# Rescheduled start-up phase and first FFN pass, boundary pooling fix-up on GpSimd, and DMA transposes of the hidden state for later macro-tiles

A Trainium2 kernel in raw Bass for eight cores, reviewed for correctness before it was run.

## The reference

~~~python
import math
import jax, jax.numpy as jnp
from jax import lax
import numpy as np
D_MODEL = 1024
BATCH = 32
SEQ = 2048
DEPTH = 1
MIX_WIDTH = D_MODEL
POOL_WIDTH = MIX_WIDTH // 2
POOL_WINDOWS = (2, 4, 8, 16)
POOL_GROUPS = len(POOL_WINDOWS)
POOL_CH = POOL_WIDTH // POOL_GROUPS
SGU_WIDTH = MIX_WIDTH - POOL_WIDTH
SGU_HEADS = 4
SGU_HD = SGU_WIDTH // SGU_HEADS
CHUNK = 128
IN_COLS = POOL_WIDTH + 2 * SGU_WIDTH
D_FF = int(math.ceil((8 * D_MODEL / 3) / 256) * 256)
LN_EPS = 1e-5
DEEPNORM_ALPHA = float((2.0 * DEPTH) ** 0.25)
DEEPNORM_BETA = float((8.0 * DEPTH) ** -0.25)
kernel_name = "hybrid_pool_sgu_deepnorm_layer"
def layer_norm(x, g, b):
    xf = x.astype(jnp.float32)
    mu = jnp.mean(xf, axis=-1, keepdims=True)
    var = jnp.mean(jnp.square(xf - mu), axis=-1, keepdims=True)
    out = (xf - mu) * lax.rsqrt(var + LN_EPS)
    return (out * g.astype(jnp.float32) + b.astype(jnp.float32)).astype(x.dtype)
def causal_multiscale_pool(xp):
    S = xp.shape[1]
    xf = xp.astype(jnp.float32)
    cs0 = jnp.pad(jnp.cumsum(xf, axis=1), ((0, 0), (1, 0), (0, 0)))
    pos = jnp.arange(1, S + 1, dtype=jnp.int32)
    outs = []
    for g, w in enumerate(POOL_WINDOWS):
        sl = slice(g * POOL_CH, (g + 1) * POOL_CH)
        c = cs0[..., sl]
        lower = jnp.pad(c, ((0, 0), (w - 1, 0), (0, 0)))[:, :S]
        cnt = jnp.minimum(pos, w).astype(jnp.float32)[None, :, None]
        outs.append((c[:, 1:] - lower) / cnt - xf[..., sl])
    return jnp.stack(outs, axis=2)
def spatial_gating(z, ln_g, ln_b, w_s, b_s):
    B, S, _ = z.shape
    u, v = z[..., :SGU_WIDTH], z[..., SGU_WIDTH:]
    v = layer_norm(v, ln_g, ln_b)
    v = v.reshape(B, S // CHUNK, CHUNK, SGU_HEADS, SGU_HD)
    mask = jnp.tril(jnp.ones((CHUNK, CHUNK), dtype=w_s.dtype))
    ws = w_s * mask[None]
    mixed = jnp.einsum('hts,bnshd->bnthd', ws, v)
    mixed = mixed + jnp.transpose(b_s)[None, None, :, :, None]
    return u * mixed.reshape(B, S, SGU_WIDTH)
def swiglu_ffn(h, w_gate_up, w_down):
    gu = jnp.einsum('bsd,df->bsf', h, w_gate_up)
    gate, up = gu[..., :D_FF], gu[..., D_FF:]
    return jnp.einsum('bsf,fd->bsd', jax.nn.silu(gate) * up, w_down)
def setup_inputs(seed: int = 0) -> dict:
    key = jax.random.key(seed)
    ks = jax.random.split(key, 16)
    f32 = jnp.float32
    def nrm(k, shape, scale):
        return jax.random.normal(k, shape, f32) * scale
    return {
        "x": jax.random.normal(ks[0], (BATCH, SEQ, D_MODEL), f32),
        "w_in": nrm(ks[1], (DEPTH, D_MODEL, IN_COLS), D_MODEL ** -0.5),
        "pool_w": nrm(ks[2], (DEPTH, POOL_GROUPS, POOL_CH, POOL_CH), POOL_CH ** -0.5),
        "pool_scale": 1.0 + nrm(ks[3], (DEPTH, POOL_WIDTH), 0.1),
        "sgu_ln_g": 1.0 + nrm(ks[4], (DEPTH, SGU_WIDTH), 0.01),
        "sgu_ln_b": nrm(ks[5], (DEPTH, SGU_WIDTH), 0.01),
        "sgu_w": nrm(ks[6], (DEPTH, SGU_HEADS, CHUNK, CHUNK), CHUNK ** -0.5),
        "sgu_b": 1.0 + nrm(ks[7], (DEPTH, SGU_HEADS, CHUNK), 0.01),
        "w_out": nrm(ks[8], (DEPTH, MIX_WIDTH, D_MODEL), MIX_WIDTH ** -0.5 * DEEPNORM_BETA),
        "ln1_g": 1.0 + nrm(ks[9], (DEPTH, D_MODEL), 0.01),
        "ln1_b": nrm(ks[10], (DEPTH, D_MODEL), 0.01),
        "w_gate_up": nrm(ks[11], (DEPTH, D_MODEL, 2 * D_FF), D_MODEL ** -0.5),
        "w_down": nrm(ks[12], (DEPTH, D_FF, D_MODEL), D_FF ** -0.5 * DEEPNORM_BETA),
        "ln2_g": 1.0 + nrm(ks[13], (DEPTH, D_MODEL), 0.01),
        "ln2_b": nrm(ks[14], (DEPTH, D_MODEL), 0.01),
    }
def reference(x, w_in, pool_w, pool_scale, sgu_ln_g, sgu_ln_b, sgu_w, sgu_b,
              w_out, ln1_g, ln1_b, w_gate_up, w_down, ln2_g, ln2_b):
    B, S, _ = x.shape
    alpha = jnp.asarray(DEEPNORM_ALPHA, dtype=x.dtype)
    for l in range(DEPTH):
        proj = jnp.einsum('bsd,dc->bsc', x, w_in[l])
        xp = proj[..., :POOL_WIDTH]
        zg = jax.nn.gelu(proj[..., POOL_WIDTH:], approximate=False)
        pooled = causal_multiscale_pool(xp)
        pool_out = jnp.einsum('bsgc,gcd->bsgd', pooled, pool_w[l].astype(jnp.float32))
        pool_out = (pool_out.reshape(B, S, POOL_WIDTH) * pool_scale[l]).astype(x.dtype)
        sgu_out = spatial_gating(zg, sgu_ln_g[l], sgu_ln_b[l], sgu_w[l], sgu_b[l])
        mix = jnp.concatenate([pool_out, sgu_out], axis=-1)
        mix = jnp.einsum('bsc,cd->bsd', mix, w_out[l])
        h = layer_norm(alpha * x + mix, ln1_g[l], ln1_b[l])
        x = layer_norm(alpha * h + swiglu_ffn(h, w_gate_up[l], w_down[l]), ln2_g[l], ln2_b[l])
    return x
~~~

## The kernel before

This version passed the check below.

Parts that the change does not touch are left out, as marked.

~~~python
import numpy as np
from contextlib import ExitStack
import concourse.bass as bass
import concourse.mybir as mybir
from concourse.bass_utils import run_bass_kernel_spmd
F32 = mybir.dt.float32
BF16 = mybir.dt.bfloat16
AF = mybir.ActivationFunctionType
ALU = mybir.AluOpType
N_CORES = 8
D = 1024
SEQ = 2048
TOK = 4 * SEQ
NBLK = TOK // 128
NMT = NBLK // 4
DFF = 2816
NJ = DFF // 128
IN_COLS = 1536
ALPHA = float(2.0 ** 0.25)
EPS = 1e-5
WINDOWS = (2, 4, 8, 16)
H_RING = 8
DN_GROUPS = (4, 4, 4, 4, 4, 2)
class Sched:
    ENGS = ("pe", "act", "dve", "pool", "sp")
# ... lines 26 to 35 left out
    def _need(self, eng, tok, raw, strict):
# ... lines 37 to 41 left out
        return tok
    def _deps(self, eng, reads, writes, strict=False):
        toks = []
        for b in reads:
# ... lines 46 to 48 left out
        for b in writes:
            t = self.last_write.get(b)
            if t is not None and self._need(eng, t, False, strict):
                toks.append(t)
            for t in self.reads.get(b, ()):
                if self._need(eng, t, False, strict):
                    toks.append(t)
        best = {}
# ... lines 57 to 65 left out
    def _commit(self, tok, reads, writes):
        for b in reads:
            self.reads.setdefault(b, []).append(tok)
        for b in writes:
            self.last_write[b] = tok
            self.reads[b] = []
    def task(self, eng, fn, reads=(), writes=(), excl=()):
        reads = list(reads) + list(excl)
        writes = list(writes) + list(excl)
        self._emit_waits(eng, self._deps(eng, reads, writes))
        self.count[eng] += 1
        tok = (self.eng_sems[eng], self.count[eng], eng, False)
        self.prog[eng].append(("op", fn, self.eng_sems[eng], 1))
        self._commit(tok, reads, writes)
        return tok
    def dma(self, q, out, in_, reads=(), writes=()):
        waits = self._deps(q, reads, writes, strict=True)
        i = self.dma_rr[q]
        self.dma_rr[q] = (i + 1) % len(self.dma_sems[q])
        sem = self.dma_sems[q][i]
        prev = self.dma_cnt[q][i]
        if prev > 0 and self.waited[q].get(id(sem), 0) < prev:
            waits.append((sem, prev))
        self._emit_waits(q, waits)
        self.dma_cnt[q][i] = prev + 16
        tok = (sem, prev + 16, None, True)
        def fn(e, out=out, in_=in_):
            return e.dma_start(out=out, in_=in_)
        self.prog[q].append(("op", fn, sem, 16))
        self._commit(tok, reads, writes)
        return tok
    def final_wait(self, eng, toks):
        best = {}
        for sem, val, prod, is_dma in toks:
            k = id(sem)
            if k not in best or best[k][1] < val:
                best[k] = (sem, val)
        self._emit_waits(eng, list(best.values()))
    def run(self, eng, handle):
        for item in self.prog[eng]:
            if item[0] == "wait":
                handle.wait_ge(item[1], item[2])
            else:
                item[1](handle).then_inc(item[2], item[3])
def build_nc():
    nc = bass.Bass("TRN2", target_bir_lowering=False)
    def din(name, shape):
        return nc.dram_tensor(name, list(shape), F32, kind="ExternalInput").ap()
# ... lines 114 to 116 left out
    wu_d = din("wu", [128, 8, 512])
    wpT_d = din("wpT", [128, 4, 1024])
    poolw_d = din("pool_w", [128, 4, 128])
    scaleB_d = din("scaleB", [128, 512])
# ... lines 121 to 134 left out
    out_d = nc.dram_tensor("out", [TOK, D], F32, kind="ExternalOutput").ap()
    scr_gu = nc.dram_tensor("scr_gu", [NJ, 128, 8, 256], BF16, kind="Internal").ap()
    scr_dn = nc.dram_tensor("scr_dn", [2, 6, 128, 4, 512], BF16, kind="Internal").ap()
    with ExitStack() as es:
        def sb(name, shape, dt):
            return es.enter_context(nc.sbuf_tensor("sb_" + name, list(shape), dt))
# ... lines 141 to 150 left out
        sbT = sb("sbT", [128, 4], F32)
        ones = sb("ones", [128, 128], BF16)
        bias = sb("bias", [128, 4, 128], F32)
        icf = sb("icf", [128, 4, 16], F32)
        ident = sb("ident", [128, 128], BF16)
        LR = 16
        lnst = sb("lnst", [128, LR, 16], F32)
        mhalf = sb("mhalf", [128, 1], F32)
        lnz = sb("lnz", [128, 24], F32)
        xT = sb("xT", [128, 8, 512], BF16)
        gvr = sb("gvr", [128, 2, 512], F32)
        vh = sb("vh", [128, 4, 512], BF16)
        xp = sb("xp", [128, 4, 528], F32)
        pA = sb("pA", [128, 528], F32)
        pB = sb("pB", [128, 528], F32)
        pC = sb("pC", [128, 16], F32)
        t1r = sb("t1r", [128, 2, 512], F32)
        gur = sb("gur", [128, 2, 512], F32)
        mixT = sb("mixT", [128, 8, 512], BF16)
        hr = sb("hr", [128, H_RING, D], F32)
        HB = 4
        hbr = sb("hbr", [128, HB, D], BF16)
        hT = sb("hT", [128, 8, 512], BF16)
        SIL = 2
        silr = sb("silr", [128, SIL, 512], F32)
        aT = sb("aT", [128, NJ, 512], BF16)
        RING = 7
        ring = sb("ring", [128, RING, 2048], BF16)
        ps = es.enter_context(nc.psum_tensor("ps", [128, 8, 512], F32))
        eng_sems = {e: es.enter_context(nc.semaphore("sem_" + e)) for e in Sched.ENGS}
        dma_sems = {q: [es.enter_context(nc.semaphore(f"dsem_{q}{i}")) for i in range(n_)]
                    for q, n_ in (("sp", 8), ("pool", 32))}
        S = Sched(eng_sems, dma_sems)
        from collections import deque
        free_banks = deque(range(8))
        def bank():
            b = free_banks.popleft()
            free_banks.append(b)
            return b
        def bank_hold():
            return free_banks.popleft()
        def bank_release(b):
            free_banks.append(b)
        def bn(b):
            return f"psb{b}"
        ln_ctr = [0]
        def ln_new():
            r = ln_ctr[0] % LR
            ln_ctr[0] += 1
            return r
        def ln_stats(r, c, src, name):
            S.task("dve", lambda v: v.bn_stats(out=lnst[:, r, 6 * c:6 * c + 6], in_=src),
                   reads=[name], writes=[f"lnst{r}_{c}"])
        def ln_fin(r, nch):
            S.task("dve", lambda v: v.bn_aggr(out=lnst[:, r, 12:14],
                                              in_=lnst[:, r, 0:6 * nch].rearrange("p (c s) -> p c s", s=6)),
                   reads=[f"lnst{r}_{c}" for c in range(nch)], writes=[f"lnmv{r}"])
            S.task("dve", lambda v: v.tensor_scalar(out=lnst[:, r, 14:15], in0=lnst[:, r, 13:14], scalar1=EPS,
                                                    scalar2=None, op0=ALU.add),
                   reads=[f"lnmv{r}"], writes=[f"lnve{r}"])
            S.task("pool", lambda g: g.tensor_tensor(out=lnst[:, r, 15:16], in0=lnst[:, r, 14:15], in1=mhalf[:],
                                                     op=ALU.pow),
                   reads=[f"lnve{r}", "mhalf"], writes=[f"lnrs{r}"])
        def ln_apply(r, src, gB_, bB_, name, gname, bname):
            S.task("dve", lambda v: v.scalar_tensor_tensor(out=src, in0=src, scalar=lnst[:, r, 12:13], in1=gB_,
                                                           op0=ALU.subtract, op1=ALU.mult),
                   reads=[name, f"lnmv{r}", gname], writes=[name])
# ... lines 218 to 220 left out
        def load_xT(mt, k0=0, k1=8):
            if mt < NMT:
                S.dma("pool", xT[:, k0:k1, :], xT_d[mt, :, k0:k1, :],
                      writes=[f"xT{k // 2}" for k in range(k0, k1, 2)])
        def load_x(gb, q="sp"):
            if gb < NBLK:
                s = gb % H_RING
                S.dma(q, hr[:, s, :], x_d[gb * 128:(gb + 1) * 128, :], writes=[f"h{s}"])
        NG = len(DN_GROUPS)
        chunks = [(half, kg) for half in range(2) for kg in range(NG)]
        NS = NJ + len(chunks)
# ... lines 232 to 240 left out
        def from_f32(mt, i):
            return mt == 0 or (mt == 1 and i % 2 == 0)
        def issue_to(n):
            while issued[0] < min(n, NMT * NS):
                mt, i = divmod(issued[0], NS)
                s = issued[0] % RING
                slot_of[mt, i] = s
                dst, src, kept = ring_ap(i, s)
                if from_f32(mt, i):
                    S.dma("pool", dst, src, writes=[f"ring{s}"])
                else:
                    S.dma("sp", dst, kept, reads=[f"scr{i}"], writes=[f"ring{s}"])
                issued[0] += 1
        def keep(mt, i):
            if (mt == 0 and i % 2) or (mt == 1 and i % 2 == 0):
                s = slot_of[mt, i]
                src, _, kept = ring_ap(i, s)
                S.dma("sp", kept, src, reads=[f"ring{s}"], writes=[f"scr{i}"])
        wpT_sb = aT[:, 0:8, :].rearrange("p a k -> p (a k)").rearrange("p (g k) -> p g k", g=4)
        XT = [f"xT{q}" for q in range(4)]
        WV = [f"wv{q}" for q in range(4)]
        WU = ["wu0", "wu1"]
        WO = [f"wout{q}" for q in range(4)]
        def staging(i):
            lo = 9 + 2 * i
            return (aT[:, lo:lo + 2, :].rearrange("p a t -> p (a t)").bitcast(F32), [f"aT{lo}", f"aT{lo + 1}"])
        def gv_buf(mt, b):
            if mt == 0 and b >= 2:
                return staging(b - 2)
            return gvr[:, b % 2, :], [f"gv{b % 2}"]
        def gu_buf(mt, h):
            if mt == 0 and h >= 2:
                return staging(h)
            return gur[:, h % 2, :], [f"gu{h % 2}"]
        tri = aT[:, 21, :].bitcast(F32)[:, 0:128]
        pw_ap, pw_n = staging(4)
        sc_ap, sc_n = staging(5)
        OUT_K = (3, 2, 1, 0, 4, 5, 6, 7)
        def prologue():
            S.task("pool", lambda g: g.memset(mhalf[:], -0.5), writes=["mhalf"])
            for q in range(4):
                load_xT(0, 2 * q, 2 * q + 2)
                S.dma("pool", wv[:, 2 * q:2 * q + 2, :], wv_d[:, 2 * q:2 * q + 2, :], writes=[f"wv{q}"])
            S.task("pool", lambda g: g.memset(ones[:], 1.0), writes=["ones"])
            for g in range(4):
                S.task("pool", lambda e, g=g: e.memset(xp[:, g, 0:16], 0.0), writes=[f"xp{g}"])
            S.dma("pool", pw_ap.rearrange("p (g d) -> p g d", g=4), poolw_d, writes=pw_n)
            S.dma("pool", sc_ap, scaleB_d, writes=sc_n)
            S.dma("pool", wpT_sb, wpT_d, writes=[f"aT{i}" for i in range(8)])
            S.dma("pool", t1r[:, 0, :].rearrange("p (h t) -> p h t", h=4), swT_d, writes=["t10"])
            S.dma("pool", tri, triu_d, writes=["aT21"])
            S.dma("pool", t1r[:, 1, :].rearrange("p (h t) -> p h t", h=4), bsB_d, writes=["t11"])
            S.dma("pool", sgT[:], sgT_d, writes=["sgT"])
            S.dma("pool", sbT[:], sbT_d, writes=["sbT"])
            S.dma("pool", icf[:], icf_d, writes=["icf"])
            for q in range(2):
                S.dma("pool", wu[:, 4 * q:4 * q + 4, :], wu_d[:, 4 * q:4 * q + 4, :], writes=[f"wu{q}"])
            for q in (1, 0, 2, 3):
                S.dma("pool", wout[:, 2 * q:2 * q + 2, :], wout_d[:, 2 * q:2 * q + 2, :], writes=[f"wout{q}"])
            S.dma("pool", ident[:], ident_d, writes=["ident"])
            for gb in range(2):
                load_x(gb, "pool")
            S.dma("pool", g1B[:], g1B_d, writes=["g1B"])
            S.dma("pool", b1B[:], b1B_d, writes=["b1B"])
            for gb in range(2, 4):
                load_x(gb, "pool")
            S.task("act", lambda a: a.activation(out=pC[:, 0:1], in_=mhalf[:], func=AF.Gelu),
                   reads=["mhalf"], writes=["pC"])
        def v_first():
            bks = [bank() for _ in range(4)]
            for q in range(4):
                for b in range(4):
                    def f(t, q=q, b=b):
                        for k in range(2 * q, 2 * q + 2):
                            ins = t.matmul(ps[:, bks[b], :], lhsT=xT[:, k, b * 128:(b + 1) * 128], rhs=wv[:, k, :],
                                           start=(k == 0), stop=(k == 7))
                        return ins
                    S.task("pe", f, reads=[XT[q], WV[q]], writes=[bn(bks[b])] if q else (),
                           excl=() if q else [bn(bks[b])])
            return bks
        def u_first():
            bks = [bank() for _ in range(4)]
            for q in range(2):
                for h in range(4):
                    def f(t, q=q, h=h):
# ... lines 326 to 328 left out
                        return ins
                    S.task("pe", f, reads=XT + [WU[q]], writes=[bn(bks[h])] if q else (),
                           excl=() if q else [bn(bks[h])])
            return bks
        def mask_sgu():
            S.task("dve", lambda v: v.tensor_tensor(out=wsT[:], in0=t1r[:, 0, :].rearrange("p (h t) -> p h t", h=4),
                                                    in1=tri.unsqueeze(1).to_broadcast([128, 4, 128]),
                                                    op=ALU.mult),
                   reads=["t10", "aT21"], writes=["wsT"])
        def fold_sgu():
            b = bank()
            S.task("pe", lambda t: t.matmul(ps[:, b, :], lhsT=ones[:], rhs=wsT[:].rearrange("p h t -> p (h t)"),
                                            start=True, stop=True),
                   reads=["ones", "wsT"], excl=[bn(b)])
            for h in range(4):
                S.task("dve", lambda v, h=h: v.scalar_tensor_tensor(
                    out=bias[:, h, :], in0=ps[:, b, h * 128:(h + 1) * 128], scalar=sbT[:, h:h + 1],
                    in1=t1r[:, 1, h * 128:(h + 1) * 128], op0=ALU.mult, op1=ALU.add),
                    reads=["sbT", "t11"], excl=[bn(b)], writes=["bias"])
        def scale_pool():
            S.task("dve", lambda v: v.tensor_tensor(out=aT[:, 8, :], in0=pw_ap, in1=sc_ap, op=ALU.mult),
                   reads=pw_n + sc_n, writes=["aT8"])
# ... lines 351 to 380 left out
        psum_ctr = [0]
        def rest(c):
            return None, lambda: c["rest"](), 0
        def it_v(mt, b, bk0=None, early=False):
            c = ctx.setdefault(("v", mt, b), {})
            c["bk"] = bk0
            def pe():
# ... lines 388 to 393 left out
                S.task("pe", f, reads=XT + WV, excl=[bn(bk)])
            def post():
                bk = c["bk"]
                ap, names = gv_buf(mt, b)
# ... lines 398 to 407 left out
            return (pe if bk0 is None else None), post, 1
        def it_vn(mt, b):
            c = ctx.setdefault(("v", mt, b), {})
            def post():
                r = c["r"]
                ap, names = gv_buf(mt, b)
# ... lines 414 to 417 left out
        def it_p(mt, g, early=False):
# ... lines 419 to 422 left out
            def pe():
# ... lines 424 to 429 left out
                S.task("pe", f, reads=XT + [f"wp{k}" for k in range(8)], excl=[bn(bk)])
            def post():
                bk = c["bk"]
                if first and mt:
                    S.task("pool", lambda e: e.memset(xp[:, g, 0:16], 0.0), writes=[xn])
                elif mt:
                    S.task("act", lambda a: a.activation(out=xp[:, g, 0:16], in_=xp[:, g, 512:528], func=AF.Copy),
                           reads=[xn], writes=[xn])
                S.task("act", lambda a: a.activation(out=xp[:, g, 16:528], in_=ps[:, bk, :], func=AF.Copy),
                       reads=[xn], excl=[bn(bk)], writes=[xn])
                if not early:
                    windows()
            def windows():
                src, sn = xp[:, g, :], xn
                step, todo = 1, []
                while step < w:
                    todo.append(step)
                    step *= 2
                for i, st in enumerate(todo):
                    lo = 17 - w + sum(todo[:i + 1])
                    dst, dn = ((pA, "pA"), (pB, "pB"))[psum_ctr[0] % 2]
                    psum_ctr[0] += 1
                    S.task("dve", lambda v, src=src, dst=dst, lo=lo, st=st: v.tensor_tensor(
                        out=dst[:, lo:528], in0=src[:, lo:528], in1=src[:, lo - st:528 - st], op=ALU.add),
                        reads=[sn], writes=[dn])
                    src, sn = dst, dn
                S.task("dve", lambda v, src=src: v.scalar_tensor_tensor(
                    out=mixT[:, g, :], in0=src[:, 16:528], scalar=1.0 / w, in1=xp[:, g, 16:528],
                    op0=ALU.mult, op1=ALU.subtract), reads=[sn, xn], writes=[f"mix{g}"])
                if first:
                    S.task("dve", lambda v, src=src: v.tensor_tensor(out=pC[:], in0=src[:, 16:32],
                                                                     in1=icf[:, g, :], op=ALU.mult),
                           reads=[sn, "icf"], writes=["pC"])
                    S.task("dve", lambda v: v.tensor_tensor(out=mixT[:, g, 0:16], in0=pC[:], in1=xp[:, g, 16:32],
                                                            op=ALU.subtract),
                           reads=["pC", xn], writes=[f"mix{g}"])
            c["rest"] = windows
            return pe, post, 1
        def it_s(mt, h):
            c = {}
            def pe():
                bk = c["bk"] = bank()
                def f(t):
                    for b in range(4):
                        ins = t.matmul(ps[:, bk, b * 128:(b + 1) * 128], lhsT=vh[:, b, h * 128:(h + 1) * 128],
                                       rhs=wsT[:, h, :], start=True, stop=True)
                    return ins
                S.task("pe", f, reads=["vh0", "vh1", "vh2", "vh3", "wsT"], excl=[bn(bk)])
            def post():
                bk, s2 = c["bk"], h % 2
                S.task("dve", lambda v: v.scalar_tensor_tensor(
                    out=t1r[:, s2, :].rearrange("p (b t) -> p b t", b=4),
                    in0=ps[:, bk, :].rearrange("p (b t) -> p b t", b=4), scalar=sgT[:, h:h + 1],
                    in1=bias[:, h, :].unsqueeze(1).to_broadcast([128, 4, 128]), op0=ALU.mult, op1=ALU.add),
                    reads=["sgT", "bias"], excl=[bn(bk)], writes=[f"t1{s2}"])
            return pe, post, 1
        def it_u(mt, h, bk0=None, early=False):
            c = ctx.setdefault(("u", mt, h), {})
            c["bk"] = bk0
            def pe():
# ... lines 490 to 495 left out
                S.task("pe", f, reads=XT + WU, excl=[bn(bk)])
            def post():
                bk = c["bk"]
                ap, names = gu_buf(mt, h)
# ... lines 500 to 503 left out
                if h == 3 and mt:
                    load_xT(mt + 1)
            def mix():
                ap, names = gu_buf(mt, h)
                S.task("dve", lambda v: v.tensor_tensor(out=mixT[:, 4 + h, :], in0=t1r[:, h % 2, :], in1=ap,
# ... lines 509 to 511 left out
            return (pe if bk0 is None else None), post, 1
        def it_o(mt, b, done=False):
            gb = mt * 4 + b
            hs = gb % H_RING
            c = ctx.setdefault(("o", gb), {})
            def pe():
# ... lines 518 to 524 left out
                S.task("pe", f, reads=[f"mix{k}" for k in range(8)] + WO, excl=[bn(b_) for b_ in bks])
            def post():
                r = c["r"] = ln_new()
                for n_, b_ in enumerate(c["bk"]):
                    z = hr[:, hs, n_ * 512:(n_ + 1) * 512]
                    S.task("dve", lambda v, z=z, b_=b_: v.scalar_tensor_tensor(
                        out=z, in0=z, scalar=ALPHA, in1=ps[:, b_, :], op0=ALU.mult, op1=ALU.add),
                        reads=[f"h{hs}"], excl=[bn(b_)], writes=[f"h{hs}"])
                    ln_stats(r, n_, z, f"h{hs}")
                ln_fin(r, 2)
            return (None if done else pe), post, 2
        def it_on(mt, b):
            gb = mt * 4 + b
            hs, hb = gb % H_RING, gb % HB
            c = ctx.setdefault(("o", gb), {})
            def post():
                ln_apply(c["r"], hr[:, hs, :], g1B[:], b1B[:], f"h{hs}", "g1B", "b1B")
                S.task("act", lambda a: a.activation(out=hbr[:, hb, :], in_=hr[:, hs, :], func=AF.Copy),
                       reads=[f"h{hs}"], writes=[f"hb{hb}"])
            return None, post, 0
        def it_t(mt, b):
            hb = (mt * 4 + b) % HB
            c = {}
            def pe():
                bk = c["bk"] = bank()
                pv = ps[:, bk, :].bitcast(BF16)
                def f(t):
                    for k in range(8):
                        ins = t.transpose(pv[:, k * 128:(k + 1) * 128], hbr[:, hb, k * 128:(k + 1) * 128], ident[:])
                    return ins
                S.task("pe", f, reads=[f"hb{hb}", "ident"], excl=[bn(bk)])
            def post():
                bk = c["bk"]
                S.task("act", lambda a: a.activation(
                    out=hT[:, :, b * 128:(b + 1) * 128],
                    in_=ps[:, bk, :].bitcast(BF16).rearrange("p (k t) -> p k t", k=8), func=AF.Copy),
                    excl=[bn(bk)], writes=[f"hT{b}"])
            return pe, post, 1
        sil_ctr = [0]
        out_toks = []
        def it_gu(j, s):
            c = {}
            def pe():
                bg, bu = bank(), bank()
                c["b"] = (bg, bu)
                def f_gu(t):
                    for k in range(8):
                        ins = t.matmul(ps[:, bg, :], lhsT=ring[:, s, 256 * k:256 * k + 128], rhs=hT[:, k, :],
                                       start=(k == 0), stop=(k == 7))
                    for k in range(8):
                        ins = t.matmul(ps[:, bu, :], lhsT=ring[:, s, 256 * k + 128:256 * k + 256], rhs=hT[:, k, :],
                                       start=(k == 0), stop=(k == 7))
                    return ins
                S.task("pe", f_gu, reads=[f"ring{s}", "hT0", "hT1", "hT2", "hT3"], excl=[bn(bg), bn(bu)])
            def post():
                bg, bu = c["b"]
                q = sil_ctr[0] % SIL
                sil_ctr[0] += 1
                S.task("act", lambda a: a.activation(out=silr[:, q, :], in_=ps[:, bg, :], func=AF.Tanh, scale=0.5),
                       excl=[bn(bg)], writes=[f"sil{q}"])
                S.task("dve", lambda v: v.scalar_tensor_tensor(out=silr[:, q, :], in0=silr[:, q, :], scalar=1.0,
                                                               in1=ps[:, bg, :], op0=ALU.add, op1=ALU.mult),
                       reads=[f"sil{q}"], excl=[bn(bg)], writes=[f"sil{q}"])
                S.task("dve", lambda v: v.scalar_tensor_tensor(out=aT[:, j, :], in0=silr[:, q, :], scalar=0.5,
                                                               in1=ps[:, bu, :], op0=ALU.mult, op1=ALU.mult),
                       reads=[f"sil{q}"], excl=[bn(bu)], writes=[f"aT{j}"])
            return pe, post, 2
        def it_ln2(mt, b, r):
            gb = mt * 4 + b
            hs = gb % H_RING
            def post():
                ln_apply(r, hr[:, hs, :], g2B[:], b2B[:], f"h{hs}", "g2B", "b2B")
                out_toks.append(S.dma("sp", out_d[gb * 128:(gb + 1) * 128, :], hr[:, hs, :], reads=[f"h{hs}"]))
            return None, post, 0
        def run_slot(parts):
            pending = []
            used = 0
            for pe, post, nb in parts:
                if pe is not None:
                    if used + nb > len(free_banks):
                        for p in pending:
                            p()
                        pending.clear()
                        used = 0
                    pe()
                    used += nb
                if post is not None:
                    pending.append(post)
            for p in pending:
                p()
        def plan(mt, ln2):
            fill = [[] for _ in range(NS)]
            for b, it in enumerate(ln2):
                fill[1 + 2 * b].append(it)
            m = mt + 1
            if m < NMT:
                if mt == 0:
                    V = [ctx["v", 1, b] for b in range(2)]
                    fill[0] += [rest(V[0]), rest(V[1])]
                    fill[1] += [it_vn(1, 0), it_v(1, 2)]
                    fill[2] += [it_vn(1, 1), it_v(1, 3)]
                    fill[3] += [it_vn(1, 2)]
                    fill[4] += [it_vn(1, 3)]
                    for i, g in enumerate((3, 2, 1, 0)):
                        fill[i].append(rest(ctx["p", 1, g]))
                    for h in range(4):
                        fill[5 + h] += [it_s(1, h)] + ([rest(ctx["u", 1, h])] if h < 2 else [it_u(1, h)])
                    for n_, d_ in (("g2B", (g2B, g2B_d)), ("b2B", (b2B, b2B_d))):
                        fill[NJ + 4].append((None, lambda n_=n_, d_=d_: S.dma("sp", d_[0][:], d_[1], writes=[n_]), 0))
                else:
                    for b in range(4):
                        fill[b].append(it_v(m, b))
                        fill[b + 1].insert(0, it_vn(m, b))
                    for i, g in enumerate((3, 2, 1, 0)):
                        fill[4 + i].append(it_p(m, g))
                    for h in range(4):
                        fill[8 + h].append(it_s(m, h))
                        fill[8 + h].append(it_u(m, h))
                o0 = 13 if mt else 10
                for b in range(4):
                    fill[o0 - 4 + 2 * b].append((None, lambda gb=m * 4 + b: load_x(gb), 0))
                    fill[o0 + 2 * b].append(it_o(m, b))
                    fill[o0 + 1 + 2 * b].insert(0, it_on(m, b))
                for b, s in enumerate((1, 2, 3, 8)):
                    fill[NJ + s].append(it_t(m, b))
            return fill
        def ffn(mt, ln2):
            fill = plan(mt, ln2)
            for j in range(NJ):
                issue_to(mt * NS + j + RING - 1)
                run_slot(fill[j] + [it_gu(j, slot_of[mt, j])])
                keep(mt, j)
            bd = None
            rs = [ln_new() for _ in range(4)]
            last = mt == NMT - 1
            for c, (half, kg) in enumerate(chunks[:NG] if last else chunks):
                issue_to(mt * NS + NJ + c + RING - 1)
                if kg == 0:
# ... lines 663 to 665 left out
                def pe(s=s, kg=kg, bd=bd, nk=nk):
                    def f_dn(t):
                        for kk in range(nk):
                            k = 4 * kg + kk
                            for b in range(4):
                                ins = t.matmul(ps[:, bd[b], :], lhsT=aT[:, k, b * 128:(b + 1) * 128],
                                               rhs=ring[:, s, 512 * kk:512 * kk + 512], start=(k == 0), stop=(k == NJ - 1))
                        return ins
                    banks = [bn(b_) for b_ in bd]
                    S.task("pe", f_dn, reads=[f"ring{s}"] + [f"aT{4 * kg + kk}" for kk in range(nk)],
                           writes=banks if kg else (), excl=() if kg else banks)
                post = None
                if kg == NG - 1:
                    def post(bd=bd, half=half):
                        for b in range(4):
                            hs = (mt * 4 + b) % H_RING
# ... lines 682 to 703 left out
        def ffn_end(mt, rs):
# ... lines 705 to 719 left out
            def add(b, c0, c1, bk):
# ... lines 721 to 725 left out
                return z, f"h{hs}"
            def center(r, src, name):
                S.task("dve", lambda v: v.scalar_tensor_tensor(out=src, in0=src, scalar=lnst[:, r, 12:13], in1=g2B[:],
                                                               op0=ALU.subtract, op1=ALU.mult),
# ... lines 730 to 738 left out
            for b in range(4):
# ... lines 740 to 742 left out
                elif b < 3:
                    down(b, 0, 512, bks[b], range(NG), True)
                else:
                    down(b, 0, 256, bks[3], range(NG), True)
                    down(b, 256, 512, bks[4], range(NG), True)
            for b in range(3):
                z, name = add(b, 0, 512, bks[b])
# ... lines 750 to 757 left out
            for q in range(2):
                z3, name3 = add(3, 256 * q, 256 * q + 256, bks[3 + q])
                S.task("dve", lambda v, q=q, z3=z3: v.bn_stats(out=lnz[:, 12 + 6 * q:18 + 6 * q], in_=z3),
                       reads=[name3], writes=[f"lnz{2 + q}"])
                if q == 0:
                    finish(rs[2], mt * 4 + 2, name, [(0, D)])
            S.task("dve", lambda v: v.bn_aggr(out=lnst[:, r, 12:14], in_=lnz[:].rearrange("p (c s) -> p c s", s=6)),
                   reads=[f"lnz{q}" for q in range(4)], writes=[f"lnmv{r}"])
            S.task("dve", lambda v: v.tensor_scalar(out=lnst[:, r, 14:15], in0=lnst[:, r, 13:14], scalar1=EPS,
                                                    scalar2=None, op0=ALU.add),
                   reads=[f"lnmv{r}"], writes=[f"lnve{r}"])
            S.task("pool", lambda g: g.tensor_tensor(out=lnst[:, r, 15:16], in0=lnst[:, r, 14:15], in1=mhalf[:],
                                                     op=ALU.pow),
                   reads=[f"lnve{r}", "mhalf"], writes=[f"lnrs{r}"])
            center(r, hr[:, gb % H_RING, :], name3)
            finish(r, gb, name3, [(0, 512), (512, D)])
        prologue()
        bks = v_first()
        for b in range(4):
            run_slot([it_v(0, b, bks[b])])
            if b:
                run_slot([it_vn(0, b - 1)])
        run_slot([it_vn(0, 3)])
        scale_pool()
        fold_pool()
        mask_sgu()
        for g in (3, 2, 1, 0):
            run_slot([it_p(0, g)])
        fold_sgu()
        bks = u_first()
        for h in range(4):
            run_slot([it_u(0, h, bks[h], early=True)])
        run_slot([it for h in range(4) for it in (it_s(0, h), rest(ctx["u", 0, h]))])
        load_xT(1)
        issue_to(RING)
        for pair in ((0, 1), (2, 3)):
            out_first(pair)
        O = [it_o(0, b, done=True) for b in range(4)]
        N = [it_on(0, b) for b in range(4)]
        run_slot([O[0], O[1], N[0]])
        run_slot([it_p(1, 3, early=True)])
        run_slot([it_t(0, 0)])
        run_slot([it_p(1, 2, early=True)])
        run_slot([O[2], N[1], it_p(1, 1, early=True)])
        run_slot([it_t(0, 1)])
        run_slot([O[3], it_p(1, 0, early=True)])
        run_slot([it_v(1, 0, early=True)])
        run_slot([N[2], it_v(1, 1, early=True)])
        run_slot([it_t(0, 2)])
        run_slot([it_u(1, 0, early=True)])
        run_slot([it_u(1, 1, early=True)])
        run_slot([N[3]])
        run_slot([it_t(0, 3)])
        ln2 = []
        for mt in range(NMT):
            ln2 = ffn(mt, ln2)
        for it in ln2:
            run_slot([it])
        S.final_wait("sp", out_toks)
        with nc.Block() as block:
            @block.sync
            def _(e):
                S.run("sp", e)
            @block.scalar
            def _(e):
                S.run("act", e)
            @block.vector
            def _(e):
                S.run("dve", e)
            @block.gpsimd
            def _(e):
                S.run("pool", e)
            @block.tensor
            def _(e):
                S.run("pe", e)
    return nc
def _constants():
    c = {}
    c["c_ident"] = np.eye(128, dtype=np.float32)
    triu = (np.arange(128)[:, None] <= np.arange(128)[None, :]).astype(np.float32)
    c["c_triu"] = triu
    icf = np.zeros((128, 4, 16), np.float32)
    for g, w in enumerate(WINDOWS):
        icf[:, g, :] = (1.0 / np.minimum(np.arange(16) + 1, w).astype(np.float32))[None, :]
    c["c_icfirst"] = icf
    return c
def _bcast(v, n=128):
    v = np.asarray(v, dtype=np.float32).reshape(1, -1)
    return np.ascontiguousarray(np.broadcast_to(v, (n, v.shape[1])))
_NC_CACHE = {}
# ... lines 848 to 881 left out
~~~

## The change

The change aims to keep TensorE busier through the start-up phase. It moves all pool, V and U projections of macro-tile 1 ahead of the first FFN, parking the extra results in parts of `aT` that the FFN has not reached yet, and it reorders the weight folds and layer norms. The 16-column correction at the start of each sequence moves from VectorE to GpSimd, with one `pC` row per pool group. From macro-tile 3 on, the bf16 hidden state is transposed by DMAs from the ACT queue, which frees TensorE, a PSUM bank and the ScalarE evacuation.

~~~diff
--- before.py
+++ after.py
@@ -77,9 +77,9 @@
         tok = (self.eng_sems[eng], self.count[eng], eng, False)
         self.prog[eng].append(("op", fn, self.eng_sems[eng], 1))
         self._commit(tok, reads, writes)
         return tok
-    def dma(self, q, out, in_, reads=(), writes=()):
+    def dma(self, q, out, in_, reads=(), writes=(), transpose=False):
         waits = self._deps(q, reads, writes, strict=True)
         i = self.dma_rr[q]
         self.dma_rr[q] = (i + 1) % len(self.dma_sems[q])
         sem = self.dma_sems[q][i]
@@ -89,9 +89,9 @@
         self._emit_waits(q, waits)
         self.dma_cnt[q][i] = prev + 16
         tok = (sem, prev + 16, None, True)
         def fn(e, out=out, in_=in_):
-            return e.dma_start(out=out, in_=in_)
+            return (e.dma_start_transpose if transpose else e.dma_start)(out=out, in_=in_)
         self.prog[q].append(("op", fn, sem, 16))
         self._commit(tok, reads, writes)
         return tok
     def final_wait(self, eng, toks):
@@ -162,9 +162,9 @@
         vh = sb("vh", [128, 4, 512], BF16)
         xp = sb("xp", [128, 4, 528], F32)
         pA = sb("pA", [128, 528], F32)
         pB = sb("pB", [128, 528], F32)
-        pC = sb("pC", [128, 16], F32)
+        pC = sb("pC", [128, 4, 16], F32)
         t1r = sb("t1r", [128, 2, 512], F32)
         gur = sb("gur", [128, 2, 512], F32)
         mixT = sb("mixT", [128, 8, 512], BF16)
         hr = sb("hr", [128, H_RING, D], F32)
@@ -178,9 +178,9 @@
         ring = sb("ring", [128, RING, 2048], BF16)
         ps = es.enter_context(nc.psum_tensor("ps", [128, 8, 512], F32))
         eng_sems = {e: es.enter_context(nc.semaphore("sem_" + e)) for e in Sched.ENGS}
         dma_sems = {q: [es.enter_context(nc.semaphore(f"dsem_{q}{i}")) for i in range(n_)]
-                    for q, n_ in (("sp", 8), ("pool", 32))}
+                    for q, n_ in (("sp", 8), ("pool", 32), ("act", 8))}
         S = Sched(eng_sems, dma_sems)
         from collections import deque
         free_banks = deque(range(8))
         def bank():
@@ -264,13 +264,13 @@
         def staging(i):
             lo = 9 + 2 * i
             return (aT[:, lo:lo + 2, :].rearrange("p a t -> p (a t)").bitcast(F32), [f"aT{lo}", f"aT{lo + 1}"])
         def gv_buf(mt, b):
-            if mt == 0 and b >= 2:
+            if mt <= 1 and b >= 2:
                 return staging(b - 2)
             return gvr[:, b % 2, :], [f"gv{b % 2}"]
         def gu_buf(mt, h):
-            if mt == 0 and h >= 2:
+            if mt <= 1 and h >= 2:
                 return staging(h)
             return gur[:, h % 2, :], [f"gu{h % 2}"]
         tri = aT[:, 21, :].bitcast(F32)[:, 0:128]
         pw_ap, pw_n = staging(4)
@@ -285,12 +285,12 @@
             for g in range(4):
                 S.task("pool", lambda e, g=g: e.memset(xp[:, g, 0:16], 0.0), writes=[f"xp{g}"])
             S.dma("pool", pw_ap.rearrange("p (g d) -> p g d", g=4), poolw_d, writes=pw_n)
             S.dma("pool", sc_ap, scaleB_d, writes=sc_n)
-            S.dma("pool", wpT_sb, wpT_d, writes=[f"aT{i}" for i in range(8)])
             S.dma("pool", t1r[:, 0, :].rearrange("p (h t) -> p h t", h=4), swT_d, writes=["t10"])
             S.dma("pool", tri, triu_d, writes=["aT21"])
             S.dma("pool", t1r[:, 1, :].rearrange("p (h t) -> p h t", h=4), bsB_d, writes=["t11"])
+            S.dma("pool", wpT_sb, wpT_d, writes=[f"aT{i}" for i in range(8)])
             S.dma("pool", sgT[:], sgT_d, writes=["sgT"])
             S.dma("pool", sbT[:], sbT_d, writes=["sbT"])
             S.dma("pool", icf[:], icf_d, writes=["icf"])
             for q in range(2):
@@ -303,10 +303,10 @@
             S.dma("pool", g1B[:], g1B_d, writes=["g1B"])
             S.dma("pool", b1B[:], b1B_d, writes=["b1B"])
             for gb in range(2, 4):
                 load_x(gb, "pool")
-            S.task("act", lambda a: a.activation(out=pC[:, 0:1], in_=mhalf[:], func=AF.Gelu),
-                   reads=["mhalf"], writes=["pC"])
+            S.task("act", lambda a: a.activation(out=pC[:, 0, 0:1], in_=mhalf[:], func=AF.Gelu),
+                   reads=["mhalf"], writes=["pC0"])
         def v_first():
             bks = [bank() for _ in range(4)]
             for q in range(4):
                 for b in range(4):
@@ -456,14 +456,14 @@
                 S.task("dve", lambda v, src=src: v.scalar_tensor_tensor(
                     out=mixT[:, g, :], in0=src[:, 16:528], scalar=1.0 / w, in1=xp[:, g, 16:528],
                     op0=ALU.mult, op1=ALU.subtract), reads=[sn, xn], writes=[f"mix{g}"])
                 if first:
-                    S.task("dve", lambda v, src=src: v.tensor_tensor(out=pC[:], in0=src[:, 16:32],
+                    S.task("pool", lambda v, src=src: v.tensor_tensor(out=pC[:, g, :], in0=src[:, 16:32],
                                                                      in1=icf[:, g, :], op=ALU.mult),
-                           reads=[sn, "icf"], writes=["pC"])
-                    S.task("dve", lambda v: v.tensor_tensor(out=mixT[:, g, 0:16], in0=pC[:], in1=xp[:, g, 16:32],
+                           reads=[sn, "icf"], writes=[f"pC{g}"])
+                    S.task("pool", lambda v: v.tensor_tensor(out=mixT[:, g, 0:16], in0=pC[:, g, :], in1=xp[:, g, 16:32],
                                                             op=ALU.subtract),
-                           reads=["pC", xn], writes=[f"mix{g}"])
+                           reads=[f"pC{g}", xn], writes=[f"mix{g}"])
             c["rest"] = windows
             return pe, post, 1
         def it_s(mt, h):
             c = {}
@@ -558,9 +558,12 @@
                 S.task("act", lambda a: a.activation(
                     out=hT[:, :, b * 128:(b + 1) * 128],
                     in_=ps[:, bk, :].bitcast(BF16).rearrange("p (k t) -> p k t", k=8), func=AF.Copy),
                     excl=[bn(bk)], writes=[f"hT{b}"])
-            return pe, post, 1
+            def by_dma():
+                S.dma("act", hT[:, :, b * 128:(b + 1) * 128], hbr[:, hb, :], reads=[f"hb{hb}"], writes=[f"hT{b}"],
+                      transpose=True)
+            return (pe, post, 1) if mt < 3 else (None, by_dma, 0)
         sil_ctr = [0]
         out_toks = []
         def it_gu(j, s):
             c = {}
@@ -618,18 +621,16 @@
                 fill[1 + 2 * b].append(it)
             m = mt + 1
             if m < NMT:
                 if mt == 0:
-                    V = [ctx["v", 1, b] for b in range(2)]
+                    V = [ctx["v", 1, b] for b in range(4)]
                     fill[0] += [rest(V[0]), rest(V[1])]
-                    fill[1] += [it_vn(1, 0), it_v(1, 2)]
-                    fill[2] += [it_vn(1, 1), it_v(1, 3)]
-                    fill[3] += [it_vn(1, 2)]
-                    fill[4] += [it_vn(1, 3)]
+                    fill[1] += [it_vn(1, 0), it_vn(1, 1), rest(V[2]), rest(V[3])]
+                    fill[2] += [it_vn(1, 2), it_vn(1, 3)]
                     for i, g in enumerate((3, 2, 1, 0)):
                         fill[i].append(rest(ctx["p", 1, g]))
                     for h in range(4):
-                        fill[5 + h] += [it_s(1, h)] + ([rest(ctx["u", 1, h])] if h < 2 else [it_u(1, h)])
+                        fill[4 + h] += [it_s(1, h), rest(ctx["u", 1, h])]
                     for n_, d_ in (("g2B", (g2B, g2B_d)), ("b2B", (b2B, b2B_d))):
                         fill[NJ + 4].append((None, lambda n_=n_, d_=d_: S.dma("sp", d_[0][:], d_[1], writes=[n_]), 0))
                 else:
                     for b in range(4):
@@ -639,9 +640,9 @@
                         fill[4 + i].append(it_p(m, g))
                     for h in range(4):
                         fill[8 + h].append(it_s(m, h))
                         fill[8 + h].append(it_u(m, h))
-                o0 = 13 if mt else 10
+                o0 = 13 if mt else 9
                 for b in range(4):
                     fill[o0 - 4 + 2 * b].append((None, lambda gb=m * 4 + b: load_x(gb), 0))
                     fill[o0 + 2 * b].append(it_o(m, b))
                     fill[o0 + 1 + 2 * b].insert(0, it_on(m, b))
@@ -772,19 +773,19 @@
             center(r, hr[:, gb % H_RING, :], name3)
             finish(r, gb, name3, [(0, 512), (512, D)])
         prologue()
         bks = v_first()
+        scale_pool()
         for b in range(4):
             run_slot([it_v(0, b, bks[b])])
-            if b:
-                run_slot([it_vn(0, b - 1)])
-        run_slot([it_vn(0, 3)])
-        scale_pool()
+        mask_sgu()
         fold_pool()
-        mask_sgu()
-        for g in (3, 2, 1, 0):
+        run_slot([it_p(0, 3)])
+        fold_sgu()
+        for b in range(4):
+            run_slot([it_vn(0, b)])
+        for g in (2, 1, 0):
             run_slot([it_p(0, g)])
-        fold_sgu()
         bks = u_first()
         for h in range(4):
             run_slot([it_u(0, h, bks[h], early=True)])
         run_slot([it for h in range(4) for it in (it_s(0, h), rest(ctx["u", 0, h]))])
@@ -793,22 +794,15 @@
         for pair in ((0, 1), (2, 3)):
             out_first(pair)
         O = [it_o(0, b, done=True) for b in range(4)]
         N = [it_on(0, b) for b in range(4)]
-        run_slot([O[0], O[1], N[0]])
-        run_slot([it_p(1, 3, early=True)])
-        run_slot([it_t(0, 0)])
-        run_slot([it_p(1, 2, early=True)])
-        run_slot([O[2], N[1], it_p(1, 1, early=True)])
-        run_slot([it_t(0, 1)])
-        run_slot([O[3], it_p(1, 0, early=True)])
-        run_slot([it_v(1, 0, early=True)])
-        run_slot([N[2], it_v(1, 1, early=True)])
-        run_slot([it_t(0, 2)])
-        run_slot([it_u(1, 0, early=True)])
-        run_slot([it_u(1, 1, early=True)])
-        run_slot([N[3]])
-        run_slot([it_t(0, 3)])
+        P = {g: it_p(1, g, early=True) for g in range(4)}
+        V = [it_v(1, b, early=True) for b in range(4)]
+        U = [it_u(1, h, early=True) for h in range(4)]
+        T = [it_t(0, b) for b in range(4)]
+        for it in (O[0], O[1], N[0], P[3], P[2], O[2], P[1], N[1], P[0], T[0], V[0], O[3], V[1], N[2], T[1],
+                   V[2], V[3], N[3], T[2], U[0], U[1], T[3], U[2], U[3]):
+            run_slot([it])
         ln2 = []
         for mt in range(NMT):
             ln2 = ffn(mt, ln2)
         for it in ln2:
~~~

## The check

The check is the build for the chip, then a run in the instruction-level simulator with its race detector on. The run must end, and the outputs must be finite and agree with the reference within bounds. The ways it can end:

A. it passes
B. a data race: two accesses to the same memory (SBUF, PSUM or DRAM) that nothing orders, a PSUM bank conflict among them
C. a semaphore race: a wait that different increments can meet, or an increment or clear that is not ordered with a wait and can change what the wait sees
D. deadlock or hang: instructions wait on each other for ever, whether the build finds the cycle, the simulator stops, or the run times out
E. NaN or inf turns up in an output or on the way
F. wrong values: finite, but they differ from the reference by more than the check allows
G. a read of memory that was never written or still holds another tile's data, or an access out of bounds
H. the build refuses the kernel: no space, an operand or instruction that the hardware rules do not allow, or a check of the builder such as low-precision accumulation
I. the chip stops the program with an error

## The review, before the run

**DMA transpose (least trusted).** `S.dma("act", hT[:, :, b * 128:(b + 1) * 128], hbr[:, hb, :], ..., transpose=True)` gives a [128, 1024] source and a [128, 8, 128] destination.
- The result is right if the builder reads this as `out[p, k, t] = in[t, 128k + p]`. A builder wanting strictly 2-D reversed shapes would refuse it. Another block order would give wrong values. The visible code settles neither.
- The Trainium skill's DMA page asks for HWDGE, a 2-byte dtype, a partition count that is a multiple of 16, an SBUF destination and 32-byte alignment. ACT, bf16 and 128 rows satisfy this, and `b * 128` is a 256-byte offset. The base alignment of `hT` rests on the allocator.
- Only ACT transposes, so the two-stream corruption in the same page does not arise.
- Ordering holds. `reads=[f"hb{hb}"]` makes ACT wait for its own write of `hb`, and the `hT{b}` write waits for the PE readers of the previous tile. The `it_gu` matmuls wait for the DMA token, and the next `it_on` write of that `hbr` slot waits for the DMA read.
- Each of the eight new semaphores gets +16 per use and is waited to `prev` before reuse. The total is 5+8+32+8 = 53 semaphores.

**PSUM rotation before the first FFN.** `out_first` fills eight banks, x to x+7. The old order already wrote x+5 before the post of `O[3]`, because `run_slot` issues `pe` first. So `O[2]` owns x+4 and x+5, and `O[3]` owns x+6 and x+7.
- New order: P3→x and P2→x+1 after O0 and O1. After O2 come P1→x+2, P0→x+3, T0→x+4 and V0→x+5. After O3 come V1→x+6 and T1→x+7.
- The second round (V2, V3, T2, U0, U1, T3, U2, U3) reuses banks whose consumers are already traced. `excl` orders the engines on each bank.

**Staging in `aT`.**
- With `mt <= 1`, V2 and V3 live in `aT9`–`aT12` and are last read by `it_vn` in `fill[2]`. `it_gu` reaches j=9 later.
- U2 and U3 live in `aT13`–`aT16` and are read in `fill[6]` and `fill[7]`, before j=13.
- `wpT_sb` (0–7), `aT8`, `pw`/`sc` (17–20) and `tri` (21) are disjoint from these. The tile-0 occupants of the staging rows are consumed earlier.
- In the prologue all four V results have separate buffers, so delaying `it_vn(0, b)` past `fold_pool` overwrites nothing visible.

**`xT`.** `U[3]`'s post issues `load_xT(2)`. It is the last item in the new list, so all twelve tile-1 projections are traced first and the DMA waits for their PE reads.

**Pool fix-up.**
- Pool's multiply reads `sn`, so it waits for VectorE. The next VectorE write of `pA`/`pB` waits for Pool.
- The subtract writes `mix{g}`, so it waits for the full-width VectorE write. PE then waits for Pool.
- The RAW on `pC{g}` is tracked, and both operations are elementwise on the same partitions. Pool touches SBUF only.
- `pC0` is also written by the Gelu warm-up, and that WAW is tracked.

**Tile-1 order in `ffn(0)`.** mix0–3 come from `fill[0..3]` and mix4–7 from `fill[4..7]`. `it_o(1,0)` is in `fill[9]`. The x loads at 5, 7, 9 and 11 precede `it_o` at 9, 11, 13 and 15. `vh` is complete after `fill[2]`, and `it_s` starts in `fill[4]`.

**LN slots.** The sequence is 0–3, 4–7, 8–11, 12–15, then `rs` wraps to 0–3, whose users are finished.

**Deadlock.** Every wait names an operation earlier in one global trace, and each engine runs in that order. No cycle can form, including ACT stalling on its transposes.

**SBUF.** With the hidden weights sized from their uses, the total is about 212.3 kB per partition before the change. `pC` adds 192 bytes. The skill's SBUF page leaves about 208 KiB (212,992 bytes) usable, so a few hundred bytes remain.

**Numerics.** The fix-up arithmetic is the same, and a bf16 transpose is exact.

Chances: A 74%, B 5%, C 1%, D 2%, E 1%, F 6%, G 2%, H 8%, I 1%.

Forecast: A.

## The result

The version passed the check. It also gave the right result on a Trainium2 chip.

## An earlier try

An earlier version of this change failed with a data race:

~~~text
RaceCondition: Single-core race (core 0)
WRITE(sb_pC) without proper synchronization with prior op READ(sb_pC) which is Pool instruction #46, but this WRITE is only synchronized with Pool instructions through #45.
Prior Instruction I-8765 :  PL TensorTensor out=[dt.bfloat16@sb_mixT_set+1536:[[4096, 128], [1, 16]]] in=[dt.float32@sb_pC_set:[[16, 128], [1, 16]], dt.float32@sb_xp_set+1600:[[2112, 128], [1, 16]]] op=AluOpType.subtract  update:S[sem_pool]++1
Current Instruction I-8767 :  PL TensorTensor out=[dt.float32@sb_pC_set:[[16, 128], [1, 16]]] in=[dt.float32@sb_pA_set+16:[[528, 128], [1, 16]], dt.float32@sb_icf_set+32:[[64, 128], [1, 16]]] op=AluOpType.mult  update:S[sem_pool]++1
~~~

From that version to this one:

~~~diff
--- before.py
+++ after.py
@@ -157,19 +157,19 @@
         lnst = sb("lnst", [128, LR, 16], F32)
         mhalf = sb("mhalf", [128, 1], F32)
         lnz = sb("lnz", [128, 24], F32)
         xT = sb("xT", [128, 8, 512], BF16)
         gvr = sb("gvr", [128, 2, 512], F32)
         vh = sb("vh", [128, 4, 512], BF16)
         xp = sb("xp", [128, 4, 528], F32)
         pA = sb("pA", [128, 528], F32)
         pB = sb("pB", [128, 528], F32)
-        pC = sb("pC", [128, 16], F32)
+        pC = sb("pC", [128, 4, 16], F32)
         t1r = sb("t1r", [128, 2, 512], F32)
         gur = sb("gur", [128, 2, 512], F32)
         mixT = sb("mixT", [128, 8, 512], BF16)
         hr = sb("hr", [128, H_RING, D], F32)
         HB = 4
         hbr = sb("hbr", [128, HB, D], BF16)
         hT = sb("hT", [128, 8, 512], BF16)
         SIL = 2
         silr = sb("silr", [128, SIL, 512], F32)
@@ -298,20 +298,20 @@
             for q in (1, 0, 2, 3):
                 S.dma("pool", wout[:, 2 * q:2 * q + 2, :], wout_d[:, 2 * q:2 * q + 2, :], writes=[f"wout{q}"])
             S.dma("pool", ident[:], ident_d, writes=["ident"])
             for gb in range(2):
                 load_x(gb, "pool")
             S.dma("pool", g1B[:], g1B_d, writes=["g1B"])
             S.dma("pool", b1B[:], b1B_d, writes=["b1B"])
             for gb in range(2, 4):
                 load_x(gb, "pool")
-            S.task("act", lambda a: a.activation(out=pC[:, 0:1], in_=mhalf[:], func=AF.Gelu),
-                   reads=["mhalf"], writes=["pC"])
+            S.task("act", lambda a: a.activation(out=pC[:, 0, 0:1], in_=mhalf[:], func=AF.Gelu),
+                   reads=["mhalf"], writes=["pC0"])
         def v_first():
             bks = [bank() for _ in range(4)]
             for q in range(4):
                 for b in range(4):
                     def f(t, q=q, b=b):
                         for k in range(2 * q, 2 * q + 2):
                             ins = t.matmul(ps[:, bks[b], :], lhsT=xT[:, k, b * 128:(b + 1) * 128], rhs=wv[:, k, :],
                                            start=(k == 0), stop=(k == 7))
                         return ins
@@ -451,24 +451,24 @@
                     psum_ctr[0] += 1
                     S.task("dve", lambda v, src=src, dst=dst, lo=lo, st=st: v.tensor_tensor(
                         out=dst[:, lo:528], in0=src[:, lo:528], in1=src[:, lo - st:528 - st], op=ALU.add),
                         reads=[sn], writes=[dn])
                     src, sn = dst, dn
                 S.task("dve", lambda v, src=src: v.scalar_tensor_tensor(
                     out=mixT[:, g, :], in0=src[:, 16:528], scalar=1.0 / w, in1=xp[:, g, 16:528],
                     op0=ALU.mult, op1=ALU.subtract), reads=[sn, xn], writes=[f"mix{g}"])
                 if first:
-                    S.task("pool", lambda v, src=src: v.tensor_tensor(out=pC[:], in0=src[:, 16:32],
+                    S.task("pool", lambda v, src=src: v.tensor_tensor(out=pC[:, g, :], in0=src[:, 16:32],
                                                                      in1=icf[:, g, :], op=ALU.mult),
-                           reads=[sn, "icf"], writes=["pC"])
-                    S.task("pool", lambda v: v.tensor_tensor(out=mixT[:, g, 0:16], in0=pC[:], in1=xp[:, g, 16:32],
+                           reads=[sn, "icf"], writes=[f"pC{g}"])
+                    S.task("pool", lambda v: v.tensor_tensor(out=mixT[:, g, 0:16], in0=pC[:, g, :], in1=xp[:, g, 16:32],
                                                             op=ALU.subtract),
-                           reads=["pC", xn], writes=[f"mix{g}"])
+                           reads=[f"pC{g}", xn], writes=[f"mix{g}"])
             c["rest"] = windows
             return pe, post, 1
         def it_s(mt, h):
             c = {}
             def pe():
                 bk = c["bk"] = bank()
                 def f(t):
                     for b in range(4):
                         ins = t.matmul(ps[:, bk, b * 128:(b + 1) * 128], lhsT=vh[:, b, h * 128:(h + 1) * 128],
~~~

## Which parts matter

Each of these was run through the same check:

- the change without its part at lines 272 to 293 (from `if mt == 0 and h >= 2:`) of the kernel before: failed with a data race ("RaceCondition: Single-core race (core 0) / WRITE(sb_gur) without proper synchronization with prior op WRITE(sb_gur) which is Activation instruction #37, but this WRITE is only synchronized with Activation instructions through #35. / Prior Instruction I-2085 : ACT Activation out=[dt.float32@sb_gur_set:[[1024, 128], [1, 512]]] in=[dt.float32@ps_set+2048:[[4096, 128], [1, 512]], 0, 1, 0] func=ActivationFunctionType.Gelu  update:S[sem_act]++1")

## Why

**One `pC` row per pool group.** This is the place the earlier try decides.
- With a single `pC`, the detector paired two Pool instructions. The prior one is the subtract of group 3: `sb_mixT_set+1536` is 3·512 and `sb_xp_set+1600` is 3·528+16. The current one is the multiply of group 2: `sb_icf_set+32` is 2·16.
- The multiply was synchronized only through Pool #45. The subtract is #46. In `windows` the group-3 multiply comes directly before that subtract, so it is #45.
- Two waits explain the value 45. The subtract waits for the multiply's `pC`, and the cross-engine write-after-read on `pA`/`pB` concerns the multiply alone. Nothing waited for the subtract before the next multiply overwrote `pC`. Pool's program order does not count as order for the detector.
- The old VectorE version had window adds between one group's subtract and the next multiply. The next multiply reads the last of those adds, which is traced after the subtract, so a wait for it on VectorE's own semaphore can cover the subtract. This follows from the code; the wait rule `_need` is partly left out.
- With `pC[:, g, :]` and the name `f"pC{g}"`, adjacent groups touch different rows, so there is no such pair. Apart from the Gelu warm-up's write to row 0, a row is reused only when its group's fix-up runs again. By then `mix{g}` has passed through PE, VectorE and back to Pool's `pow`.

**Parking tile 1's results.**
- The list before the first FFN now runs all four U posts, while their consumers `rest(ctx["u", 1, h])` sit in `fill[4 + h]`. Four values need four buffers.
- `gu_buf` with `mt <= 1` gives h=2 and h=3 `aT13`–`aT14` and `aT15`–`aT16`.
- The run without that part raced on `sb_gur`, against an Activation write at the start of slot 0. With only `gur[:, h % 2, :]`, h=0 and h=2 both write that slot with no traced read between them, so only a same-engine write-after-write remained, and it was not waited for.
- A wait alone would not have repaired that version: U2 would still replace U0 before its use (not run).
- The part left out also covers the moved `wpT_d` load, but that load does not touch `gur`.
- `gv_buf` follows the same argument for V2 and V3 in `aT9`–`aT12`; leaving it out was not run. `it_vn` reads them in `fill[2]`, the U results are read in `fill[6]` and `fill[7]`, and `it_gu` first writes `aT9` at j=9 and `aT13` at j=13.

**DMA transposes.**
- `it_t` uses them from macro-tile 3 to 15: 13·4 = 52 transfers over eight semaphores.
- `waits.append((sem, prev))` finishes the previous transfer on a semaphore before its next use, so two transfers in flight never share one.
- With `reads=[f"hb{hb}"]` the ACT queue waits for ACT's own write of `hb`. `writes=[f"hT{b}"]` waits for the gate/up matmuls, which are all traced before `fill[NJ + s]`.
- The pass settles that the builder accepts the [128, 8, 128] destination and that its block order matches `hT`.

**`xT`.** `load_xT(mt + 1)` sits in the post of `it_u` with h=3, and `U[3]` ends the list. An earlier place would let a later tile-1 projection read tile 2's data (not run).

**Not settled.** No run isolates the PSUM rotation, the reordered prologue or the DMA transposes. The pass covers them together.

## On a chip

The version gave the right result on a Trainium2 chip, so the DMA transposes worked there in that run. The Trainium skill's page "DMA: Bandwidth & Descriptors" says that transposes in flight from two issuing streams can corrupt each other silently on silicon; the changed code issues its transposes from ACT alone. How repeatable the result is over many chip runs rests on nothing shown.

## The review in hindsight

The forecast was right. The deciding step was to follow each moved result to its reader: U2 and U3 in `aT13`–`aT16`, read in `fill[6]` and `fill[7]` before j=13. The run without the `gu_buf` part confirms that this separation is needed.

The weak step is the pool fix-up. "The RAW on `pC{g}` is tracked" names only the read after the write. The hazard that broke the earlier try was the opposite one: a Pool write after a Pool read, with no wait that covered the read. The review never said why `pC` needs four rows, and its reasons would have passed the single-row version as well. The visible hint was the change of `pC` to `[128, 4, 16]` together with the move to "pool". It should have led to the question of what orders one group's subtract against the next group's multiply.

The DMA layout was rightly left open as the least trusted place.

## What to carry to other kernels

When a short read-then-overwrite sequence moves to another engine, check the write-after-read on that same engine: waits that came from neighbouring work on the old engine may not exist on the new one. A scratch row per group removes the pair between neighbouring groups; wherever a row is reused, find the wait that covers its last read.

When producers are hoisted ahead of their consumers, count the live results against the buffers. A two-slot ring that served alternating producer and consumer fails once four producers run first.
